# A change to a kernel

A Trainium2 kernel in raw Bass. Each change is traced through the code before it is run; then its result is given, and at the end why.

## The inputs

From the reference program:

~~~python
D_MODEL = 1024
BATCH = 1
SEQ = 512
DEPTH = 2
GRID_W = 64
CTX_LEN = 256
HEAD_DIM = 64
GLA_HEADS = 4
NA_HEADS = 6
SWA_HEADS = 6
SWA_KV_HEADS = 2
GLA_W = GLA_HEADS * HEAD_DIM
NA_W = NA_HEADS * HEAD_DIM
SWA_W = SWA_HEADS * HEAD_DIM
SWA_KV_W = SWA_KV_HEADS * HEAD_DIM
MIX_WIDTH = GLA_W + NA_W + SWA_W
GLA_RANK = 16
GLA_TAU = 16.0
GLA_CHUNK = 64
NA_KH = 8
NA_KW = 16
NA_QW = 16
NA_CB = NA_KW + NA_QW
SWA_WINDOW = 128
SWA_BLOCK = 128
ROPE_THETA = 10000.0
NORM_EPS = 1e-6
D_FF = -(-8 * D_MODEL // (3 * 256)) * 256
IN_SPLITS = (GLA_W, GLA_W, GLA_W, GLA_W, GLA_RANK, GLA_RANK, NA_W, NA_W, NA_W, SWA_W, SWA_KV_W, SWA_KV_W)
IN_WIDTH = sum(IN_SPLITS)
D_MIX = D_MODEL
ATT_HEADS = 8
ATT_HEAD_DIM = 64
ATT_WIDTH = ATT_HEADS * ATT_HEAD_DIM
MLSTM_HEADS = 4
MLSTM_HEAD_DIM = 128
MLSTM_WIDTH = MLSTM_HEADS * MLSTM_HEAD_DIM
Q_RANK = 256
N_IDX_HEADS = 8
IDX_DIM = 64
INDEX_TOPK = 256
Q_BLOCK = 128
MLSTM_CHUNK = 64
CONV_WIDTH = 4
EPS = 1e-6
IN_COLS = sum(IN_SPLITS_2)
def setup_inputs(seed=0):
    out = dict(first_inputs(seed))
    for name, value in second_inputs(seed + 1).items():
        if name != "x":
            out[name + "_2"] = value
    return out
def setup_inputs(seed=0):
    import zlib
    import numpy as np
    out = dict(_drawn_inputs(seed))
    spreads = {}
    factors = {'gla_norm': 3.992,
     'na_rpb': 24.297,
     'swa_sink': 64.0,
     'conv_b_2': 22.198,
     'b_igate_2': 64.0,
     'mlstm_out_norm_2': 4.411,
     'q_latent_norm_2': 5.448,
     'attn_out_norm_2': 5.861,
     'ffn_norm_post_2': 2.776}
    for name, (base, spread) in spreads.items():
        noise = np.random.default_rng([zlib.crc32(name.encode()), seed]).standard_normal(out[name].shape)
        drawn = base * np.exp(spread * noise) if base else spread * noise
        out[name] = jnp.asarray(drawn.astype(out[name].dtype))
    for name, factor in factors.items():
        out[name] = (out[name] * factor).astype(out[name].dtype)
    return out
~~~

## The kernel

This version passes the check below. Parts that the changes do not touch are left out, as marked.

~~~python
from contextlib import ExitStack
import numpy as np
import concourse.bass as bass
from concourse import mybir
F32 = mybir.dt.float32
F32R = mybir.dt.float32r
I32 = mybir.dt.int32
ALU = mybir.AluOpType
ACT = mybir.ActivationFunctionType
AX = mybir.AxisListType.X
PT = 128
D = 1024
KD = D // PT
CTX_T, LAT_T = 2, 4
# ... lines 15 to 17 left out
KF = FF // PT
NEG = -1.0e30
TAKEN = -3.0e38
EPS = 1e-6
# ... lines 22 to 95 left out
        self.ps, self.name, self.filled = ps, name, sems[name]
        self.emptied = {who: sems[n] for who, n in emptied.items()}
        self.past, self.count = [], {"a": 0, "d": 0}
# ... lines 99 to 105 left out
    def fill(self, pe, by):
        g = self._next(by)
        if g >= len(self.ps):
            who, n = self.past[g - len(self.ps)]
            pe.wait_ge(self.emptied[who], n)
        return self.ps[g % len(self.ps)]
    def free(self, pe, i):
        g = len(self.past) - 1
        while g >= 0 and g % len(self.ps) != i:
            g -= 1
        if g >= 0:
            who, n = self.past[g]
            pe.wait_ge(self.emptied[who], n)
# ... lines 119 to 124 left out
    def filled_so_far(self):
        return len(self.past)
    def emptied_by(self, who):
        return self.count[who]
# ... lines 129 to 133 left out
        for who in self.emptied:
            if self.count[who]:
                eng.wait_ge(self.emptied[who], self.count[who])
class Vectors:
    def __init__(self, second, nxt):
        self.second, self.rows = second, 1 if second else 2
        self.next = 66 if second else 32
        self.n_next = len(nxt["c"]) if nxt else 0
        self.count = self.next + 8 * self.n_next
        names = ("c", "c_ctx", "norm1", "norm2", "q_latent_norm", "conv_b", "conv_w")
        self.at = dict(zip(names, (0, None, 8, 16, 24, 26, 34) if second else (0, 8, 16, 24, None, None, None)))
    def loads(self, w, nxt, VR, BR, PO):
# ... lines 146 to 152 left out
        for q in range(4):
# ... lines 154 to 156 left out
            lane = slice(32 * q, 32 * q + 32)
            out.append((BR[lane, :].rearrange("p (c n) -> p c n", n=PT), quarter(w["b_mod"])))
            if self.second:
# ... lines 160 to 166 stand in the diff
    R = 1 if second else 2
    W = W2 if second else W1
    T0 = CTX_T if second else 0
    O0 = 0 if with_ctx else CTX_T
    IN_T, OUT_T = range(T0, NT), range(O0, NT)
# ... lines 172 to 178 left out
    XV = X.rearrange("p (t n) -> p t n", n=D)
    HH, HL = (T[n + ("_2" if second else "_1")].rearrange("p (k n) -> p k n", k=KD) for n in ("h_high", "h_low"))
# ... lines 181 to 189 left out
    XNV = P[:, XN:XN + NT * D].rearrange("p (t n) -> p t n", n=D)
    GOFF = CTX_T * PT if second else 0
    YBV = P[:, YB:YB + LAT_T * D].rearrange("p (t n) -> p t n", n=D)
    GBV = GB.rearrange("p (s r n) -> p s r n", s=2, r=2)
# ... lines 194 to 199 left out
    MT = SM[:, 272:272 + 32 * R].rearrange("p (s k r) -> p s k r", s=4, r=R)
    AT = SM[:, 336:336 + 16 * R].rearrange("p (s k r) -> p s k r", s=2, r=R)
    ssq, rstd = SM[:, 368:416], SM[:, 416:464]
    nm, rs, rr, fl = SM[:, 464:468], SM[:, 468:472], SM[:, 472:476], SM[:, 476:480]
    NMX, RSM, RCP, SNK = SM[:, 540:556], SM[:, 556:572], SM[:, 572:588], SM[:, 588:604]
    DEC = SM[:, 480:528].rearrange("p (d f c) -> p d f c", d=2, f=2)
    SINK, NSINK = SM[:, 528:534], SM[:, 534:540]
# ... lines 207 to 210 left out
    PF = SM[:, 780:784]
    ROPE = CN[:, C_ROPE:C_ROPE + 256].rearrange("p (t c f) -> p t c f", t=4, c=2)
    ones_col = CN[:, C_ONE:C_ONE + 1]
# ... lines 214 to 219 stand in the diff
    V_C, V_CC, V_N1, V_N2, V_QL, V_CB, V_CWT = (own.at[n] for n in ("c", "c_ctx", "norm1", "norm2", "q_latent_norm", "conv_b", "conv_w"))
# ... lines 221 to 228 left out
    def unit(src, k, n, split=True):
# ... lines 230 to 234 left out
    def cols(wt, a, n, k0, k1, split=True):
        unit(wt[:, a:a + n].rearrange("(k p) n -> p k n", p=PT)[:, k0:k1], k1 - k0, n, split)
    n_slots = 4 * len(chunks)
    beside_slot = [min(m, n_slots - 1 - (31 - m) // 2) for m in range(32)]
    for j, (a, n, _) in enumerate(chunks):
# ... lines 240 to 257 left out
    for m0, m1 in PARTS:
        for m in range(m0, m1):
            for n, a in w["gate_up"]:
# ... lines 261 to 264 left out
                    beside[len(weight_units) - 1] = [2 * m - 3 if first_of_two else 2 * m - 2]
# ... lines 266 to 273 stand in the diff
        n = W_IN2_FIRST if following["second"] else 428
        early_units = [(slots[i][:, 0:2 * n].rearrange("p (k n) -> p k n", n=n),
                        following["w"]["w_in"][:, 0:n].rearrange("(k p) n -> p k n", p=PT)[:, 2 * i:2 * i + 2]) for i in range(LAND)]
# ... lines 277 to 288 left out
    def norm_banks(which, free):
        return Banks([PS[i] for i in free], "turned%d" % which, S, {"d": "normed_low%d" % which})
# ... lines 291 to 400 left out
        first = [order[0][0], order[1][0]]
    YF = [A_K, A_K + 128, A_K + 256, A_K + 384, M_Q, M_Q + 128, M_Q + 256, M_Q + 384] if second else \
         [G_Q, G_Q + 128, N_Q, N_Q + 128, N_Q + 256, S_Q, S_Q + 128, S_Q + 256]
    def spans(tt):
        out = []
        if tt[0] < CTX_T:
            out.append((0, CTX_T * PT, R - 1))
        return out + [(CTX_T * PT, LAT_T * PT, 0)]
# ... lines 409 to 422 left out
    first_mod_release = []
# ... lines 424 to 430 stand in the diff
        if len(bank.shape) == 2:
            bank = bank.rearrange("p (n r c) -> p n r c", r=8, n=4)
        return bank, h.rearrange("p (r n c) -> p n r c", r=8, n=4)
    with nc.Block() as block:
        @block.tensor
        def _(pe):
            B = banks()
            mine = dict(part=0)
            def warm(n, i=None):
                if i is None:
                    i = len(B.past) % 8
                    B.free(pe, i)
                for _ in range(n):
                    pe.matmul(PS[i], ident, CN[:, C_TRI:C_TRI + 512], start=True, stop=True)
# ... lines 445 to 455 left out
            def part_used(mm):
                mm.then_inc(S["unit_part"], 1)
                mine["part"] += 1
# ... lines 459 to 481 stand in the diff
                        part_used(mm)
                    if after:
                        after(k // 2)
            def wait_normed(which, tt):
                pe.wait_ge(S["normed%d" % which], (len(tt) + 1) // 2)
                pe.wait_ge(S["normed_act%d" % which], len(tt) // 2)
            def turn_norm(T, tt, f):
                for a, cnt, r in spans(tt):
                    bank = T.fill(pe, "d")
                    for i in range(cnt // PT):
# ... lines 492 to 508 stand in the diff
                    by.append(by.pop(0))
                    for i in range(cnt // PT):
                        mm = pe.transpose(bank[:, i * PT:(i + 1) * PT], src(a // PT + i), ident)
                    mm.then_inc(S["filled"], 1)
# ... lines 513 to 563 left out
            if start_loads:
                warm(4)
                wait_normed(0, IN_T)
                for f in range(KD):
                    there[f] = turn_norm(B, IN_T, f)
# ... lines 569 to 579 stand in the diff
                    for f in (4 + 2 * slot, 5 + 2 * slot):
                        there[f] = turn_norm(turned0, IN_T, f)
# ... lines 582 to 875 left out
            def first_block():
                free = free_for_norm(B)
                T1 = norm_banks(1, free)
                for i in free:
# ... lines 880 to 886 stand in the diff
                    pe.wait_ge(S["normed_low1"], there[k])
                    for later, by in enumerate("ad"):
# ... lines 889 to 909 left out
            for m0, m1 in PARTS:
                ready = {}
                for m in range(m0, m1):
# ... lines 913 to 918 left out
                    for by in "ad":
                        wh, wl = next_unit()
                        for a, cnt, r in spans(OUT_T):
                            gate_up(B.fill(pe, by), wh, wl, a, cnt, range(KD)).then_inc(S["filled"], 1)
                        used()
                        if by == "d":
# ... lines 925 to 932 stand in the diff
                        pe.transpose(bank[:, 0:then.count], VR[0:then.count, :], ident[0:then.count, 0:then.count]).then_inc(S["filled"], 1)
# ... lines 934 to 943 left out
        def _(sp):
# ... lines 945 to 955 left out
            for j, (dst, src, _, _) in enumerate(weight_units):
# ... lines 957 to 985 left out
                for i in beside.get(j, ()) if nxt else ():
                    if i == 0:
                        sp.wait_ge(S["mod_room"], 1)
                        for d_, s_ in then_loads:
                            sp.dma_start(d_, s_).then_inc(S["then_loaded"], 16)
# ... lines 991 to 1001 stand in the diff
# ... lines 1002 to 1005 left out
            else:
                steps = [0]
                def step(ins):
                    steps[0] += 1
                    ins.then_inc(S["pool_step"], 1)
                    pool.wait_ge(S["pool_step"], steps[0])
# ... lines 1012 to 1044 left out
                for n in range(LAT_T):
                    pool.wait_ge(S["emptied_act"], n + 1)
                    rotate(QQ[:, n, :], n)
                    pool.sem_inc(S["query_rope"], 1)
# ... lines 1049 to 1054 stand in the diff
            steps = [0]
            def step(ins):
                steps[0] += 1
                ins.then_inc(S["act_step"], 1)
                act.wait_ge(S["act_step"], steps[0])
# ... lines 1060 to 1072 left out
            def modulate(which, tt, T, ff=range(KD)):
                if start_loads:
                    act.wait_ge(S["scales%d" % which], 1)
                for f in ff:
                    for a, cnt, r in spans(tt):
                        bank = T.share(act)
                        act.activation(HH[:, f, a - GOFF:a - GOFF + cnt], bank[:, 0:cnt], ACT.Identity, scale=AT[:, which, f, r:r + 1],
                                       bias=MT[:, 2 * which, f, r:r + 1]).then_inc(S["h_high"], 1)
                        n = mod_parts[which]
                        mod_parts[which] += 1
                        if f % 2:
                            act.wait_ge(T.emptied["d"], T.emptied_by("d") - 2)
                            act.activation(TMP[n % 2][:, 0:cnt], bank[:, 0:cnt], ACT.Identity, scale=AT[:, which, f, r:r + 1],
                                           bias=MT[:, 2 * which, f, r:r + 1]).then_inc(S["tmp_act"], 1)
            mod_parts = [0, 0]
            def roots(n):
# ... lines 1089 to 1107 stand in the diff
                act.sem_inc(S["out_squared"], 1)
            def residual_squares(j, i, t):
                act.wait_ge(S["x_half"], len(OUT_T) * j + i + 1)
                half = slice(512 * j, 512 * (j + 1))
                step(act.activation(XNV[:, t, half], XV[:, t, half], ACT.Square, accum_out=(SQ_LEFT, SQ_RIGHT)[j][:, i:i + 1]))
            def left_mean():
                n = len(OUT_T)
                step(act.activation(SQ_BIAS[:, 0:n], SQ_LEFT[:, 0:n], ACT.Identity, scale=1.0 / D, bias=eps_col))
# ... lines 1116 to 1118 left out
            def mixed_out():
# ... lines 1120 to 1147 left out
                if second:
                    for i, t in enumerate(OUT_T):
                        act.wait_ge(S["x_done"], i + 1)
                        step(act.activation(XNV[:, t, :], XV[:, t, :], ACT.Square, accum_out=SQ_X[:, i:i + 1]))
                        act.activation(R_X[:, i:i + 1], SQ_X[:, i:i + 1], ACT.Sqrt, scale=1.0 / D, bias=eps_col).then_inc(S["tile_root"], 1)
                    for i, t in enumerate(OUT_T):
# ... lines 1154 to 1166 stand in the diff
                    if bank is not None:
                        src, to = bank[:, 0:cnt], dst(a, cnt)
                        if blocks and cnt == 512:
                            src, to = (src.rearrange("p (r n c) -> p n r c", r=8, n=4), to.rearrange("p (n r c) -> p n r c", r=8, n=4))
# ... lines 1171 to 1209 left out
            def silu_rows(at, event, c32=SC32):
                out = c32.rearrange("p k (m r) -> p k m r", r=len(at))
                for r, v in enumerate(at):
# ... lines 1213 to 1219 stand in the diff
                silu_rows([V_C, V_CC], "silu_c", C_IN)
# ... lines 1221 to 1227 stand in the diff
                        for r in range(rows):
                            bank = B.empty(act, "a", "a")
                            copy_out(bank[:, :], GBV[:, s_, r, half * 512:(half + 1) * 512])
# ... lines 1231 to 1239 stand in the diff
                bank, q = side.empty(act, "a", "a"), relus[0]
# ... lines 1241 to 1380 left out
            for m0, m1 in PARTS:
# ... lines 1382 to 1397 left out
                        B.empty(act, "d", "a")
# ... lines 1399 to 1406 stand in the diff
                    if following and (half, m1) == (0, KF):
# ... lines 1408 to 1418 stand in the diff
            steps = [0]
            def step(ins):
                steps[0] += 1
                ins.then_inc(S["dve_step"], 1)
                dve.wait_ge(S["dve_step"], steps[0])
            def copy_out(bank, dst):
                dve.tensor_copy(dst, bank).then_inc(S["emptied_dve"], 1)
            nroot = [0]
            def inverse_root(n, width, dst=None):
                dve.tensor_scalar(ssq[:, 0:n], ssq[:, 0:n], 1.0 / width, EPS, ALU.mult, ALU.add).then_inc(S["mean_sq"], 1)
                nroot[0] += 1
                dve.wait_ge(S["root"], nroot[0])
                step(dve.reciprocal(rstd[:, 0:n], ssq[:, 0:n]))
            nsquared = [0]
# ... lines 1433 to 1451 stand in the diff
                nsplit[0] += 1
# ... lines 1453 to 1463 left out
            def modulate(which, tt, T, ff=range(KD)):
                for f in ff:
                    for a, cnt, r in spans(tt):
                        n = mod_parts[which]
                        bank, tmp = after_high(T), TMP[n % 2]
                        sem = T.emptied["d"]
                        if n >= 2:
                            dve.wait_ge(sem, T.emptied_by("d") - 2)
                        mod_parts[which] += 1
                        if f % 2:
                            from_act[0] += 1
                            dve.wait_ge(S["tmp_act"], from_act[0])
                        else:
                            step(dve.tensor_scalar(tmp[:, 0:cnt], bank[:, 0:cnt], AT[:, which, f, r:r + 1],
                                                   MT[:, 2 * which, f, r:r + 1], ALU.mult, ALU.add))
                        low(f, a, cnt, tmp[:, 0:cnt], sem)
# ... lines 1480 to 1525 left out
                    dve.tensor_tensor_reduce(to, src, u["bias"], -1.0, first, ALU.add, ALU.min, NMX[:, c:c + 1]).then_inc(S["mix_max"], 1)
# ... lines 1527 to 1568 left out
            def mlstm_attention():
# ... lines 1570 to 1601 left out
# ... lines 1602 to 1608 stand in the diff
                dve.tensor_copy(VT[:, 0:own.count], bank[:, 0:own.count]).then_inc(S["emptied_dve"], 1)
                dve.wait_ge(S["emptied_dve"], 1)
                dve.sem_inc(S["vectors"], 1)
# ... lines 1612 to 1618 left out
                dve.tensor_tensor(rows, rows, bank[:, 0:PT], ALU.add).then_inc(S["emptied_dve"], 1)
# ... lines 1620 to 1632 left out
            if start_loads:
# ... lines 1634 to 1640 stand in the diff
                dve.sem_inc(S["mod_rows"], 1)
# ... lines 1642 to 1645 left out
            def mod_scales(s_, of=own, mt=MT, at=AT):
# ... lines 1647 to 1651 left out
                if start_loads and of is own:
                    dve.sem_inc(S["scales%d" % s_], 1)
            if start_loads:
# ... lines 1655 to 1663 stand in the diff
# ... lines 1664 to 1679 left out
            def beside_projection(j, i):
# ... lines 1681 to 1684 left out
# ... lines 1685 to 1696 stand in the diff
                    step(dve.reciprocal(rstd[:, 0:LAT_T], ssq[:, 0:LAT_T]))
# ... lines 1698 to 1905 left out
                dve.tensor_copy(BC.rearrange("p t h -> p (t h)"), bank[:, 0:16]).then_inc(S["emptied_dve"], 1)
# ... lines 1907 to 1911 left out
                dve.tensor_scalar(TOP[0][:, 256:768], bank[0:4, :], 0.0, None, ALU.max).then_inc(S["emptied_dve"], 1)
# ... lines 1913 to 1920 left out
                dve.tensor_tensor(LF.rearrange("p t h -> p (t h)"), BC.rearrange("p t h -> p (t h)"), bank[:, 0:16], ALU.add).then_inc(S["emptied_dve"], 1)
# ... lines 1922 to 1932 left out
                    dve.tensor_tensor(to, src, high.bitcast(F32), ALU.subtract).then_inc(S["emptied_dve"], 1)
            def add_gated(which, bank, t, half, last):
                r = 1 if t < CTX_T else 0
                a = 512 * half
                dve.tensor_tensor(FT, bank[:, :], GBV[:, which, r, a:a + 512], ALU.mult).then_inc(S["emptied_dve"], 1)
                dve.wait_ge(S["emptied_dve"], B.emptied_by("d"))
                ins = dve.tensor_tensor(XV[:, t, a:a + 512], XV[:, t, a:a + 512], FT, ALU.add)
                if which == 0:
# ... lines 1941 to 1957 stand in the diff
                for t in OUT_T:
# ... lines 1959 to 1962 left out
                    y = YBV[:, t - CTX_T, 512 * half:512 * (half + 1)]
                    if more:
# ... lines 1965 to 1971 stand in the diff
                dve.wait_ge(S["out_squared"], LAT_T * j + i + 1)
                dve.tensor_tensor(YBV[:, i, half], bank[:, :], GBV[:, 0, 0, half], ALU.mult).then_inc(S["emptied_dve"], 1)
# ... lines 1974 to 1978 left out
                dve.scalar_tensor_tensor(x, YBV[:, i, :], R_POST[:, i:i + 1], x, ALU.mult, ALU.add).then_inc(S["x_done"], 1)
# ... lines 1980 to 1985 left out
                    dve.tensor_scalar(XNV[:, t, :], XV[:, t, :], R_X[:, i:i + 1], None, ALU.mult).then_inc(S["normed1"], 1)
# ... lines 1987 to 2023 left out
            for m0, m1 in PARTS:
# ... lines 2025 to 2041 left out
                        dve.tensor_tensor(GL[:, m - m0, at], FT[:, 0:cnt], GH[:, m - m0, at].bitcast(F32), ALU.subtract).then_inc(S["emptied_dve"], 1)
# ... lines 2043 to 2053 left out
                for half in range(2):
# ... lines 2055 to 2057 left out
                    if following and (half, m1) == (0, KF):
                        bank = B.empty(dve, "d", "d")
                        dve.tensor_copy(VT[:, 0:then.count], bank[:, 0:then.count]).then_inc(S["emptied_dve"], 1)
                        mod_columns(0, MT_THEN)
                        mod_columns(1, MT_THEN)
                        mod_scales(0, then, MT_THEN, AT_THEN)
# ... lines 2064 to 2071 stand in the diff
    at, g = 0, 0
    while at + units[at]["size"] <= i:
# ... lines 2074 to 2096 left out
def program(nc, a, out):
    with ExitStack() as stack:
        def sb(name, n, dt=F32):
            return stack.enter_context(nc.sbuf_tensor(name, [PT, n], dt))[:, :]
        at = {}
        T = dict(X=sb("x_res", NT * D))
# ... lines 2103 to 2105 left out
        T.update(W=sb("weights", LAND * UNIT), weights_high=sb("weights_high", 2 * UNIT, F32R),
                 weights_low=sb("weights_low", 2 * UNIT, F32R), C=sb("constants", C_N), G=sb("gates", 4 * D),
                 SM=sb("small", 928), PI=sb("positions_sb", 4, I32))
# ... lines 2109 to 2112 left out
        T["PSA"] = stack.enter_context(nc.psum_tensor("banks", [PT, 4096], F32))[:, :]
        T["PS"] = [T["PSA"][:, 512 * i:512 * (i + 1)] for i in range(8)]
        S = Semaphores(nc, stack)
        X, P = T["X"], T["P"]
        XV = X.rearrange("p (t n) -> p t n", n=D)
        def end_of_layer():
            nc.all_engine_barrier(sems_to_clear=S.all())
# ... lines 2120 to 2122 left out
        layers = []
# ... lines 2124 to 2137 left out
        for l in range(2):
# ... lines 2139 to 2142 left out
            w = dict(w_mod=mat("w_mod"), b_mod=row("b_mod"), c=b["c"], norm1=row("mix_norm_pre"), norm2=row("ffn_norm_pre"),
                     w_in=mat("w_in"), w_q_up=mat("w_q_up"), w_qidx_up=mat("w_qidx_up"), w_out=mat("w_out"),
                     w_down=mat("w_down"), gate=mat("w_gate_up"), gate_up=(("gate", 0), ("gate", FF)),
                     q_latent_norm=row("q_latent_norm"), conv_b=row("conv_b"), conv_w=mat("conv_w"),
                     post1=row("mix_norm_post"), post2=row("ffn_norm_post"), attn_out_norm=row("attn_out_norm"),
# ... lines 2148 to 2185 stand in the diff
    nc = bacc.Bacc("TRN2", target_bir_lowering=False, num_devices=1)
# ... lines 2187 to 2200 left out
    for l in range(2):
        args["v_na_%d" % l] = nc.dram_tensor("v_na_%d" % l, (LAT_T * PT, 384), F32, kind="Internal").ap()
# ... lines 2203 to 2206 left out
~~~

## The check

Each version is built for the chip and then run in the instruction-level simulator with its race detector on. The run must end, and the outputs must be finite and agree with the reference within bounds. A version can fail by a data race, a semaphore race, a deadlock, NaN or inf, wrong values, a read of memory that it has not written, or a refusal by the build. The simulator fills memory that was never written with NaN and refuses most reads of bytes that still belong to an earlier tile.

## Change 1, to the kernel above

~~~diff
--- before.py
+++ after.py
@@ -160,7 +160,7 @@
                 out += [(PO[lane, 256 * i:256 * (i + 1)].rearrange("p (c n) -> p c n", n=PT), quarter(w[n]))
                         for i, n in enumerate(("post1", "post2"))]
         return out
-def layer(nc, T, w, sems, second, with_ctx, nxt, start_loads=(), following=None, squares=False, squares_after=False):
+def layer(nc, T, w, sems, second, with_ctx, nxt, start_loads=(), following=None, squares=False, gained=None, rescaled=False, store=None):
     X, P, SC, WR, CN, GB, SM = T["X"], T["P"], T["SC"], T["W"], T["C"], T["G"], T["SM"]
     PS, PSA = T["PS"], T["PSA"]
     S = sems
@@ -214,6 +214,10 @@
     eps_col = CN[:, C_EPS:C_EPS + 1]
     SQ_LEFT, SQ_RIGHT, SQ_BIAS = SM[:, 784:790], SM[:, 792:798], SM[:, 800:806]
     R_POST, SQ_X, R_X = SM[:, 808:814], SM[:, 816:822], SM[:, 824:830]
+    SQ2_LEFT, SQ2_RIGHT, MEAN_SQ, SQ2_BIAS, R_FIRST = (SM[:, 832 + 8 * i:832 + 8 * i + LAT_T] for i in range(5))
+    GAIN = SC[:, 4096:4096 + D]
+    XGV = SC[:, 8192:12288].rearrange("p (t n) -> p t n", n=D)
+    YGV = SC[:, 4096:8192].rearrange("p (t n) -> p t n", n=D)
     PI32 = T["PI"]
     own = Vectors(second, nxt)
     then = Vectors(following["second"], following["nxt"]) if following else None
@@ -266,8 +270,8 @@
                 elif m and not first_of_two:
                     beside[len(weight_units) - 1] = ([0] if m == 1 else [m + 1] if m > m0 else []) + ([m + 2] if m == m1 - 1 else [])
         for half in range(2):
-            for k in range(m0, m1, 2):
-                cols(w["w_down"], 512 * half, 512, k, min(k + 2, m1))
+            for k, kn in pairs_of(m0, m1):
+                cols(w["w_down"], 512 * half, 512, k, kn)
     n_of = {j: s_ for s_, j in enumerate(split_of)}
     early_units = []
     if following:
@@ -424,7 +428,10 @@
     mod_release = []
     turn = "ad"
     normed_by = "dadd" if second else "daddad"[:len(OUT_T)]
+    normed0_by = "daddad"[:len(IN_T)]
     keeps = "aa" if second else turn
+    weighed_at = {}
+    last_filled = []
     def by_rows(f, bank, h):
         if second or not 2 <= f <= 4 or h.shape[-1] != 512:
             return bank, h
@@ -459,23 +466,24 @@
                 release.append(("unit_part", mine["part"]))
             def product(ah, al, tt, off, n, k0, k1, by, ready=None, B=B, after=None, behind=None, low="emptied_dve"):
                 out_banks = {}
-                for k in range(k0, k1, 2):
-                    kn = min(k + 2, k1)
+                for k, kn in pairs_of(k0, k1):
                     wh, wl = next_unit()
-                    if ready:
-                        pe.wait_ge(S[low], ready[kn - 1])
-                    for i, t in enumerate(tt):
-                        if k == k0:
-                            if behind:
-                                behind.free(pe, len(B.past) % 6)
-                            out_banks[t] = B.fill(pe, by(i))
-                        at = slice(t * PT - off[1], (t + 1) * PT - off[1])
-                        for kk in range(k, kn):
-                            for q, (x, wt) in enumerate(((ah, wh), (ah, wl), (al, wh))):
-                                mm = pe.matmul(out_banks[t][:, 0:n], x[:, kk - off[0], at], wt[:, kk - k, :],
-                                               start=(kk == k0 and q == 0), stop=(kk == k1 - 1 and q == 2))
-                        if kn == k1:
-                            mm.then_inc(B.filled, 1)
+                    for first in range(k, kn) if ready and k < 2 else (k,):
+                        last = first + 1 if ready and k < 2 else kn
+                        if ready:
+                            pe.wait_ge(S[low], ready[last - 1])
+                        for i, t in enumerate(tt):
+                            if first == k0:
+                                if behind:
+                                    behind.free(pe, len(B.past) % 6)
+                                out_banks[t] = B.fill(pe, by(i))
+                            at = slice(t * PT - off[1], (t + 1) * PT - off[1])
+                            for kk in range(first, last):
+                                for q, (x, wt) in enumerate(((ah, wh), (ah, wl), (al, wh))):
+                                    mm = pe.matmul(out_banks[t][:, 0:n], x[:, kk - off[0], at], wt[:, kk - k, :],
+                                                   start=(kk == k0 and q == 0), stop=(kk == k1 - 1 and q == 2))
+                            if last == k1:
+                                mm.then_inc(B.filled, 1)
                     if kn == k1:
                         release.append((B.name, B.filled_so_far()))
                     else:
@@ -492,17 +500,17 @@
                         mm = pe.transpose(bank[:, i * PT:(i + 1) * PT], XNV[:, a // PT + i, f * PT:(f + 1) * PT], ident)
                     mm.then_inc(T.filled, 1)
                 return T.emptied_by("d")
-            def turn_normed(T, ff):
-                to = {(f, a): T.fill(pe, "d") for f in ff for a, _, _ in spans(OUT_T)}
-                for i, t in enumerate(OUT_T):
-                    who = normed_by[i]
-                    pe.wait_ge(S["normed1" if who == "d" else "normed_act1"], normed_by[:i + 1].count(who))
+            def turn_normed(which, T, tt, by, ff):
+                to = {(f, a): T.fill(pe, "d") for f in ff for a, _, _ in spans(tt)}
+                for i, t in enumerate(tt):
+                    who = by[i]
+                    pe.wait_ge(S[("normed%d" if who == "d" else "normed_act%d") % which], by[:i + 1].count(who))
                     for f in ff:
-                        a = [a for a, _, _ in spans(OUT_T) if a <= t * PT][-1]
+                        a = [a for a, _, _ in spans(tt) if a <= t * PT][-1]
                         mm = pe.transpose(to[f, a][:, t * PT - a:(t + 1) * PT - a], XNV[:, t, f * PT:(f + 1) * PT], ident)
-                        if t == OUT_T[-1]:
-                            mm.then_inc(T.filled, len(spans(OUT_T)))
-                return [T.emptied_by("d") - len(spans(OUT_T)) * (len(ff) - 1 - i) for i in range(len(ff))]
+                        if t == tt[-1]:
+                            mm.then_inc(T.filled, len(spans(tt)))
+                return [T.emptied_by("d") - len(spans(tt)) * (len(ff) - 1 - i) for i in range(len(ff))]
             def turn_columns(src, by, tt=None):
                 for a, cnt, r in spans(tt or IN_T):
                     bank = B.fill(pe, by[0])
@@ -569,11 +577,11 @@
                 warm(3)
                 turned0 = B
             else:
-                if not squares:
-                    warm(5)
-                wait_normed(0, IN_T)
                 turned0 = norm_banks(0, range(4, 8))
-                for f in range(4):
+                ahead = 4 // len(spans(IN_T))
+                for f, low_done in enumerate(turn_normed(0, turned0, IN_T, normed0_by, range(ahead))):
+                    there[f] = low_done
+                for f in range(ahead, 4):
                     there[f] = turn_norm(turned0, IN_T, f)
             def turn_beside(slot):
                 if not start_loads and slot < 2:
@@ -880,7 +888,7 @@
                     B.free(pe, i)
                 there = {}
                 ahead = 4 // len(spans(OUT_T))
-                for f, low_done in enumerate(turn_normed(T1, range(ahead))):
+                for f, low_done in enumerate(turn_normed(1, T1, OUT_T, normed_by, range(ahead))):
                     there[f] = low_done
                 both = []
                 for k in range(KD):
@@ -925,8 +933,11 @@
                             ready[m] = B.emptied_by("d")
                         for i in mods_of(m, by):
                             mod_beside(i)
+                if m1 == KF:
+                    last_filled.append(B.filled_so_far())
                 for half in range(2):
                     product(GH, GL, OUT_T, (m0, GOFF), 512, m0, m1, lambda i: "d", ready)
+                    weighed_at[half] = B.emptied_by("d") - len(OUT_T)
                     if following and (half, m1) == (0, KF):
                         pe.wait_ge(S["then_loaded"], n_then)
                         bank = B.fill(pe, "d")
@@ -991,11 +1002,19 @@
                     else:
                         sp.wait_ge(S["filled"], mod_release[i - 1])
                     sp.dma_start(SLM[0], mod_source(nxt["w_mod"], i)).then_inc(S["mod_landed"], 16)
+            if gained is not None:
+                sp.wait_ge(S["filled"], last_filled[0])
+                sp.dma_start(GAIN, gained.broadcast_to([PT, D])).then_inc(S["gain_loaded"], 16)
             for i, (dst, src) in enumerate(early_units):
                 unit_free(sp, max(j for j in range(len(weight_units)) if j % LAND == i))
                 sp.dma_start(dst, src).then_inc(S["early"], 16)
             if early_units:
                 sp.wait_ge(S["early"], 16 * LAND)
+            if store is not None:
+                for i, t in enumerate(OUT_T):
+                    sp.wait_ge(S["x_final"], i + 1)
+                    sp.dma_start(store[:, i, :], XV[:, t, :]).then_inc(S["stored"], 16)
+                sp.wait_ge(S["stored"], 16 * len(OUT_T))
         @block.gpsimd
         def _(pool):
             if not second:
@@ -1049,6 +1068,11 @@
                 pool.wait_ge(S["mix_out"], group_of(units, len(units) - 1) + 1)
                 pool.memset(VA[:, :, :, 128:129], 1.0).then_inc(S["v_ones"], 1)
                 pool.tensor_copy(VA[:, :, :, 0:128], PW[:, :, M_V:M_V + 512].rearrange("p t (h e) -> p t h e", e=128)).then_inc(S["v_ones"], 1)
+                for j in range(2):
+                    half = slice(512 * j, 512 * (j + 1))
+                    for i in range(LAT_T):
+                        pool.wait_ge(S["emptied_dve"], weighed_at[j] + i + 1)
+                        pool.tensor_tensor(YGV[:, i, half], YBV[:, i, half], GBV[:, 1, 0, half], ALU.mult).then_inc(S["y_gained"], 1)
         @block.scalar
         def _(act):
             B = banks()
@@ -1089,19 +1113,18 @@
                 nroot[0] += 1
                 act.wait_ge(S["mean_sq"], nroot[0])
                 act.activation(ssq[:, 0:n], ssq[:, 0:n], ACT.Sqrt).then_inc(S["root"], 1)
-            def norm(which, tt):
+            def norm(tt):
+                if not squares:
+                    for i, t in list(enumerate(tt))[1::2]:
+                        ins = act.activation(XNV[:, t, :], XV[:, t, :], ACT.Square, accum_out=ssq[:, i:i + 1])
+                    ins.then_inc(S["squared"], 1)
+                    roots(len(tt))
+                    act.wait_ge(S["inverse0"], 1)
                 for i, t in enumerate(tt):
-                    if which:
-                        act.wait_ge(S["x_done"], i + 1)
-                    if which or i % 2 and not squares:
-                        ins = act.activation(XNV[:, t, :], XV[:, t, :], ACT.Square, accum_out=ssq[:, i:i + 1])
-                if which or not squares:
-                    ins.then_inc(S["squared"], 1)
-                roots(len(tt))
-                act.wait_ge(S["inverse%d" % which], 1)
-                for i, t in enumerate(tt):
-                    if i % 2:
-                        act.activation(XNV[:, t, :], XV[:, t, :], ACT.Copy, scale=rstd[:, i:i + 1]).then_inc(S["normed_act%d" % which], 1)
+                    if normed0_by[i] == "a":
+                        x = XGV[:, t - CTX_T, :] if rescaled else XV[:, t, :]
+                        r = R_X[:, i:i + 1] if squares else rstd[:, i:i + 1]
+                        act.activation(XNV[:, t, :], x, ACT.Copy, scale=r).then_inc(S["normed_act0"], 1)
             def product_squares(j, i):
                 bank = B.share(act)
                 step(act.activation(P[:, 512 * i:512 * (i + 1)], bank[:, :], ACT.Square, accum_out=(SQ_LEFT, SQ_RIGHT)[j][:, i:i + 1]))
@@ -1154,13 +1177,53 @@
                         if normed_by[i] == "a":
                             normed_tile(i, t)
                 split()
-            def output_squares(junk):
-                for t in range(LAT_T):
+            def last_squares(j):
+                for i, t in enumerate(OUT_T):
                     B.empty(act, "d", "a")
-                    act.wait_ge(S["emptied_dve"], B.emptied_by("d"))
-                    ins = act.activation(junk[:, D * t:D * (t + 1)], YBV[:, t, :], ACT.Square, accum_out=ssq[:, t:t + 1])
-                ins.then_inc(S["squared"], 1)
-                roots(LAT_T)
+                    if second:
+                        act.wait_ge(S["emptied_dve"], B.emptied_by("d"))
+                        last_square(YBV[:, i], j, i, (SQ_LEFT, SQ_RIGHT)[j])
+                        if j:
+                            act.activation(R_POST[:, i:i + 1], SQ_RIGHT[:, i:i + 1], ACT.Sqrt, scale=1.0 / D,
+                                           bias=SQ_BIAS[:, i:i + 1]).then_inc(S["last_root"], 1)
+                    elif gained is None or not j:
+                        act.wait_ge(S["x_last"], len(OUT_T) * j + i + 1)
+                        last_square(XV[:, t], j, i, (SQ_LEFT, SQ_RIGHT)[j])
+                        if gained is not None:
+                            act.wait_ge(S["x_gained"], i + 1)
+                            last_square(XGV[:, i], j, i, SQ2_LEFT)
+                        if j:
+                            act.activation(R_X[:, i:i + 1], SQ_RIGHT[:, i:i + 1], ACT.Sqrt, scale=1.0 / D,
+                                           bias=SQ_BIAS[:, i:i + 1]).then_inc(S["end_root"], 1)
+                if not j:
+                    if gained is not None:
+                        act.activation(SQ2_LEFT, SQ2_LEFT, ACT.Copy, scale=1.0 / D)
+                    left_mean()
+            def last_square(src, j, i, to):
+                half = slice(512 * j, 512 * (j + 1))
+                step(act.activation(SC[:, 512 * i:512 * (i + 1)], src[:, half], ACT.Square, accum_out=to[:, i:i + 1]))
+            def gained_roots():
+                for i0 in (0, 2):
+                    two = slice(i0, i0 + 2)
+                    for i in (i0, i0 + 1):
+                        act.wait_ge(S["x_last"], LAT_T + i + 1)
+                        last_square(XV[:, OUT_T[i]], 1, i, SQ_RIGHT)
+                    for i in (i0, i0 + 1):
+                        step(act.activation(MEAN_SQ[:, i:i + 1], SQ_RIGHT[:, i:i + 1], ACT.Identity, scale=1.0 / D, bias=SQ_BIAS[:, i:i + 1]))
+                        step(act.activation(SQ2_BIAS[:, i:i + 1], MEAN_SQ[:, i:i + 1], ACT.Identity, scale=EPS, bias=SQ2_LEFT[:, i:i + 1]))
+                    for i in (i0, i0 + 1):
+                        act.wait_ge(S["x_gained"], LAT_T + i + 1)
+                        last_square(XGV[:, i], 1, i, SQ2_RIGHT)
+                        act.activation(R_X[:, i:i + 1], SQ2_RIGHT[:, i:i + 1], ACT.Sqrt, scale=1.0 / D,
+                                       bias=SQ2_BIAS[:, i:i + 1]).then_inc(S["end_root"], 1)
+            def tile_roots():
+                for i, t in enumerate(OUT_T):
+                    act.wait_ge(S["x_final"], i + 1)
+                    if i < len(OUT_T) - 1:
+                        step(act.activation(SC[:, 0:D], XV[:, t, :], ACT.Square, accum_out=SQ_X[:, i:i + 1]))
+                    else:
+                        act.wait_ge(S["x_squared"], 1)
+                    act.activation(R_X[:, i:i + 1], SQ_X[:, i:i + 1], ACT.Sqrt, scale=1.0 / D, bias=eps_col).then_inc(S["end_root"], 1)
             def columns(dst, by, tt=None, scale=1.0, blocks=False):
                 for a, cnt, r in spans(tt or IN_T):
                     bank = B.empty(act, by, "a")
@@ -1213,7 +1276,7 @@
                     ins = act.activation(out[:, :, :, r], VT[:, v:v + 8].unsqueeze(2).broadcast_to([PT, KD, 32 // len(at)]), ACT.Silu)
                 ins.then_inc(S[event], 1)
             if not start_loads:
-                norm(0, IN_T)
+                norm(IN_T)
             else:
                 act.wait_ge(S["vectors"], 1)
                 B.empty(act, "d", "a")
@@ -1221,7 +1284,7 @@
                 for _ in range(8):
                     B.empty(act, "d", "a")
                 act.wait_ge(S["x_loaded"], 32)
-                norm(0, IN_T)
+                norm(IN_T)
             def mod_gates(which, rows):
                 for s_ in which:
                     for half in range(2):
@@ -1231,9 +1294,13 @@
             if start_loads:
                 B.empty(act, "d", "a")
             split()
+            turned0 = B if start_loads else norm_banks(0, range(4, 8))
+            if not start_loads:
+                modulate(0, IN_T, turned0, range(2))
             split()
-            turned0 = B if start_loads else norm_banks(0, range(4, 8))
-            modulate(0, IN_T, turned0, range(KD if start_loads else 4))
+            modulate(0, IN_T, turned0, range(KD) if start_loads else range(2, 4))
+            if rescaled:
+                act.activation(R_FIRST, MEAN_SQ, ACT.Sqrt).then_inc(S["first_root"], 1)
             def kept(dst, src, scale=1.0, func=ACT.Copy):
                 act.activation(dst, src, func, scale=scale).then_inc(S["side_kept"], 1)
             def relu_beside(n):
@@ -1399,8 +1466,10 @@
                 for half in range(2):
                     for k in range(m0, m1, 2):
                         ahead()
-                    if second and half and m1 == KF:
-                        output_squares(SC[:, 0:LAT_T * D])
+                    if half and m1 == KF:
+                        act.activation(nm[:, 0:1], ones_col, ACT.Sqrt)
+                    if m1 == KF:
+                        last_squares(half)
                     else:
                         for _ in OUT_T:
                             B.empty(act, "d", "a")
@@ -1408,11 +1477,10 @@
                         for _ in range(3):
                             B.empty(act, "d", "a")
                         mod_gates(range(1), then.rows)
-            if squares_after:
-                act.activation(nm[:, 0:1], ones_col, ACT.Sqrt)
-                for i, t in enumerate(OUT_T):
-                    act.wait_ge(S["x_final"], i + 1)
-                    act.activation(SC[:, D * i:D * (i + 1)], XV[:, t, :], ACT.Square, accum_out=ssq[:, i:i + 1])
+            if gained is not None:
+                gained_roots()
+            elif second and store is None:
+                tile_roots()
         @block.vector
         def _(dve):
             B = banks()
@@ -1433,19 +1501,25 @@
             def squared():
                 nsquared[0] += 1
                 dve.wait_ge(S["squared"], nsquared[0])
-            def norm(which, tt):
-                if which:
-                    dve.wait_ge(S["x_done"], len(tt))
-                elif not squares:
+            def norm(tt):
+                if not squares:
                     for i, t in list(enumerate(tt))[::2]:
                         ins = dve.tensor_tensor_reduce(XNV[:, t, :], XV[:, t, :], XV[:, t, :], 1.0, 0.0, ALU.mult, ALU.add, ssq[:, i:i + 1])
                     step(ins)
-                if which or not squares:
                     squared()
-                inverse_root(len(tt), D)
-                dve.sem_inc(S["inverse%d" % which], 1)
-                for i, t in list(enumerate(tt))[::2]:
-                    dve.tensor_scalar(XNV[:, t, :], XV[:, t, :], rstd[:, i:i + 1], None, ALU.mult).then_inc(S["normed%d" % which], 1)
+                    inverse_root(len(tt), D)
+                    dve.sem_inc(S["inverse0"], 1)
+                for i, t in enumerate(tt):
+                    if normed0_by[i] == "d":
+                        x = XGV[:, t - CTX_T, :] if rescaled else XV[:, t, :]
+                        r = R_X[:, i:i + 1] if squares else rstd[:, i:i + 1]
+                        dve.tensor_scalar(XNV[:, t, :], x, r, None, ALU.mult).then_inc(S["normed0"], 1)
+            def rescale(i):
+                if i == 0:
+                    dve.wait_ge(S["first_root"], 1)
+                    step(dve.reciprocal(R_FIRST, R_FIRST))
+                for k in (i, i + 1):
+                    dve.tensor_scalar(XV[:, CTX_T + k, :], XGV[:, k, :], R_FIRST[:, k:k + 1], None, ALU.mult)
             nsplit, nhigh = [0], [0]
             def split():
                 s_ = nsplit[0]
@@ -1602,7 +1676,7 @@
                 output(ML_H - 1)
                 dve.wait_ge(S["ml_out"], ML_H)
             if not start_loads:
-                norm(0, IN_T)
+                norm(IN_T)
             else:
                 dve.wait_ge(S["small"], n_small)
                 bank = B.empty(dve, "d", "d")
@@ -1634,7 +1708,7 @@
                 for i in range(4):
                     add_rows(B, S["emptied_dve"], i // 2)
                 dve.wait_ge(S["x_loaded"], 32)
-                norm(0, IN_T)
+                norm(IN_T)
                 for i in range(4, 8):
                     add_rows(B, S["emptied_dve"], i // 2)
                 dve.wait_ge(S["emptied_dve"], B.emptied_by("d"))
@@ -1655,9 +1729,11 @@
                 mod_columns(0)
                 mod_scales(0)
             split()
+            turned0 = B if start_loads else norm_banks(0, range(4, 8))
+            if not start_loads:
+                modulate(0, IN_T, turned0, range(2))
             split()
-            turned0 = B if start_loads else norm_banks(0, range(4, 8))
-            modulate(0, IN_T, turned0, range(KD if start_loads else 4))
+            modulate(0, IN_T, turned0, range(KD) if start_loads else range(2, 4))
             def all_modulated():
                 turned0.all_emptied(dve)
                 dve.sem_inc(S["h_ready"], 1)
@@ -1685,12 +1761,16 @@
                 slot = 4 * j + i
                 if slot == 3:
                     angles()
+                    if rescaled:
+                        rescale(0)
                 elif slot == 4:
                     for k in range(LAT_T):
                         c = pr(CTX_T + k, A_C, 256)
                         ins = dve.tensor_tensor_reduce(QQI[0][:, 0:256], c, c, 1.0, 0.0, ALU.mult, ALU.add, ssq[:, k:k + 1])
                         step(ins)
                     dve.tensor_scalar(ssq[:, 0:LAT_T], ssq[:, 0:LAT_T], 1.0 / 256, EPS, ALU.mult, ALU.add).then_inc(S["mean_sq"], 1)
+                    if rescaled:
+                        rescale(2)
                 elif slot == 5:
                     nroot[0] += 1
                     dve.wait_ge(S["root"], nroot[0])
@@ -1941,17 +2021,24 @@
                     ins.then_inc(S["x_half"], 1)
                     halves[0] += 1
                     dve.wait_ge(S["x_half"], halves[0])
-                    return
-                step(ins)
-                if half == 1 and last:
-                    dve.sem_inc(S["x_final"], 1)
-            def add_normed(which):
-                dve.wait_ge(S["emptied_dve"], B.emptied_by("d"))
-                squared()
-                inverse_root(LAT_T, D)
-                for t in range(LAT_T):
-                    step(dve.scalar_tensor_tensor(YBV[:, t, :], YBV[:, t, :], rstd[:, t:t + 1], GBV[:, which, 0, :], ALU.mult, ALU.mult))
-                    dve.tensor_tensor(XV[:, CTX_T + t, :], XV[:, CTX_T + t, :], YBV[:, t, :], ALU.add).then_inc(S["x_done" if which == 0 else "x_final"], 1)
+                elif last:
+                    ins.then_inc(S["x_last"], 1)
+                    lasts[0] += 1
+                    dve.wait_ge(S["x_last"], lasts[0])
+                    if gained is not None:
+                        dve.wait_ge(S["gain_loaded"], 16)
+                        dve.tensor_tensor(XGV[:, t - CTX_T, a:a + 512], XV[:, t, a:a + 512], GAIN[:, a:a + 512], ALU.mult).then_inc(S["x_gained"], 1)
+                else:
+                    step(ins)
+            def last_tile(i):
+                x = XV[:, CTX_T + i, :]
+                dve.wait_ge(S["last_root"], i + 1)
+                step(dve.reciprocal(R_POST[:, i:i + 1], R_POST[:, i:i + 1]))
+                dve.wait_ge(S["y_gained"], LAT_T + i + 1)
+                dve.scalar_tensor_tensor(x, YGV[:, i, :], R_POST[:, i:i + 1], x, ALU.mult, ALU.add).then_inc(S["x_final"], 1)
+                if i == LAT_T - 1 and store is None:
+                    dve.wait_ge(S["x_final"], LAT_T)
+                    dve.tensor_tensor_reduce(SC[:, D:2 * D], x, x, 1.0, 0.0, ALU.mult, ALU.add, SQ_X[:, i:i + 1]).then_inc(S["x_squared"], 1)
             def outputs(which, half, more=False, last=False):
                 if more:
                     dve.wait_ge(S["emptied_dve"], B.emptied_by("d"))
@@ -1965,7 +2052,11 @@
                         dve.tensor_tensor(y, y, bank[:, :], ALU.add).then_inc(S["emptied_dve"], 1)
                     else:
                         copy_out(bank[:, :], y)
-            halves = [0]
+                    if last and half and t > OUT_T[0]:
+                        last_tile(t - 1 - CTX_T)
+                if second and last and half:
+                    last_tile(LAT_T - 1)
+            halves, lasts = [0], [0]
             def weighed_tile(j, i):
                 bank = B.share(dve)
                 half = slice(512 * j, 512 * (j + 1))
@@ -2064,8 +2155,12 @@
                         mod_scales(1, then, MT_THEN, AT_THEN)
                         for _ in range(2 * then.rows):
                             B.empty(dve, "a", "d")
-            if second:
-                add_normed(1)
+            if following:
+                dve.wait_ge(S["end_root"], len(OUT_T))
+                dve.reciprocal(R_X[:, 0:len(OUT_T)], R_X[:, 0:len(OUT_T)])
+def pairs_of(k0, k1):
+    odd = (k1 - k0) % 2
+    return [(k0, k0 + 1)] * odd + [(k, k + 2) for k in range(k0 + odd, k1, 2)]
 def n_fifth(units, i):
     return sum(u["n"] > 512 for u in units[1:i:2])
 def group_of(units, i):
@@ -2148,38 +2243,12 @@
                      mlstm_out_norm=row("mlstm_out_norm"), b_igate=row("b_igate"), b_fgate=row("b_fgate"),
                      positions=b["positions"])
             layers.append(dict(w=w, second=True, nxt=dict(w_mod=b["w_mod"][1], c=[b["c"]]) if l == 0 else None))
-        for l in range(2):
-            layer(nc, T, layers[l]["w"], S, False, l == 0, layers[l]["nxt"], start if l == 0 else (), layers[l + 1], l == 1, True)
+        gain = a["final_norm"].rearrange("(a n) -> a n", a=1)
+        tiles_out = out.rearrange("a (t p) n -> p (a t) n", p=PT)
+        for l in range(4):
+            layer(nc, T, layers[l]["w"], S, l >= 2, l == 0, layers[l]["nxt"], start if l == 0 else (), layers[l + 1] if l < 3 else None,
+                  squares=l > 0, gained=gain if l == 1 else None, rescaled=l == 2, store=tiles_out if l == 3 else None)
             end_of_layer()
-        ssq, rstd = T["SM"][:, 368:372], T["SM"][:, 416:420]
-        gain = P[:, 0:D]
-        with nc.Block() as block:
-            @block.sync
-            def _(sp):
-                sp.dma_start(gain, a["final_norm"].rearrange("(a n) -> a n", a=1).broadcast_to([PT, D])).then_inc(S["small"], 16)
-            @block.vector
-            def _(dve):
-                dve.tensor_scalar(ssq, ssq, 1.0 / D, EPS, ALU.mult, ALU.add).then_inc(S["mean_sq"], 1)
-                dve.wait_ge(S["root"], 1)
-                dve.reciprocal(rstd, ssq).then_inc(S["dve_step"], 1)
-                dve.wait_ge(S["dve_step"], 1)
-                dve.wait_ge(S["small"], 16)
-                for t in range(LAT_T):
-                    x = XV[:, CTX_T + t, :]
-                    dve.scalar_tensor_tensor(x, x, rstd[:, t:t + 1], gain, ALU.mult, ALU.mult)
-            @block.scalar
-            def _(act):
-                act.wait_ge(S["mean_sq"], 1)
-                act.activation(ssq, ssq, ACT.Sqrt).then_inc(S["root"], 1)
-        end_of_layer()
-        for l in (2, 3):
-            layer(nc, T, layers[l]["w"], S, True, False, layers[l]["nxt"], (), layers[l + 1] if l == 2 else None, l == 3, l == 2)
-            end_of_layer()
-        with nc.Block() as block:
-            @block.sync
-            def _(sp):
-                sp.dma_start(out.rearrange("a (t p) n -> p (a t) n", p=PT), XV[:, CTX_T:]).then_inc(S["stored"], 16)
-                sp.wait_ge(S["stored"], 16)
 def kernel(**inputs):
     import concourse.bacc as bacc
     from concourse.bass_utils import run_bass_kernel_spmd
~~~

### Trace

1. The diff, hunk by hunk.
 - `layer` signature: `squares_after` goes; `gained`, `rescaled` and `store` come.
 - New views: SM columns 832 to 868; SC at 4096 and 8192 (`GAIN`, `YGV`, `XGV`).
 - `w_down` units are cut by `pairs_of`.
 - `normed0_by = "daddad"[:len(IN_T)]`, `weighed_at` and `last_filled` are added.
 - `product` splits early pairs; `turn_normed` becomes general and serves norm 0 where `start_loads` is empty.
 - PE records `last_filled` and `weighed_at`; SP loads `GAIN` and stores output tiles; Pool writes `YGV`.
 - ScalarE: new `norm`, `last_squares`, `gained_roots` and `tile_roots`; `modulate` is interleaved with `split`.
 - VectorE: new `norm`, `rescale`, `add_gated` and `last_tile`, and a closing reciprocal of `R_X`.
 - Driver: one loop of four layers; the separate final-norm blocks go.

2. SM views. `SM[:, 832 + 8 * i:832 + 8 * i + LAT_T]` for i = 0..4 ends at 868, and SM has 928 columns. They start above `R_X`, which ends at 830, so they overlap none of the printed views.

3. `pairs_of`. For (0, 7) it gives (0,1), (1,3), (3,5), (5,7): four units, as `range(0, 7, 2)` does. The loader and `product` use the same function, and the `ahead()` loops run the same number of times. In `product` with `ready` and k < 2, pair (0,2) becomes first = 0, last = 1, then first = 1, last = 2. The bank is filled at `first == k0`, and `last == k1` still fires once per tile. This agrees.

4. The gain algebra. The first final norm gives x·g·r with r² = 1/(m + eps). The next norm then divides x·g by sqrt(mean((xg)²) + eps·(m + eps)). `SQ2_BIAS` is `MEAN_SQ`·EPS plus the scaled `SQ2_LEFT`, and the Sqrt adds `SQ2_RIGHT`/D. The formula matches. `R_FIRST` is sqrt of `MEAN_SQ`, later inverted by `step(dve.reciprocal(R_FIRST, R_FIRST))`.

5. Norm 0 on the producing engines. In layer 0, `second` is False, so T0 = 0. With CTX_T = 2 and LAT_T = 4, `IN_T` has 6 tiles and `normed0_by` is "daddad". VectorE runs `if normed0_by[i] == "d"` at i = 0, 2, 3, 5, so `normed0` gets 4 increments. ScalarE runs `if normed0_by[i] == "a"` at i = 1, 4, so `normed_act0` gets 2 increments. The former code gave ScalarE `if i % 2`, i = 1, 3, 5, which was 3, and VectorE `[::2]`, also 3.

6. Who waits on those counts? Layers 1 to 3 go through `turn_normed(0, turned0, IN_T, normed0_by, ...)`. There `by[:i + 1].count(who)` ends at 4 and 2 for layer 1. For the four tiles of a second layer, "dadd" ends at 3 and 1. These agree with the producers.

7. Layer 0 is called with `start if l == 0 else ()`, so the other branch is taken. Its lines are outside every hunk: `if start_loads: warm(4); wait_normed(0, IN_T)`, followed by `turn_norm(B, IN_T, f)` for each f. Does the unchanged `wait_normed` accept the new division of tiles? It reads:
 - `pe.wait_ge(S["normed%d" % which], (len(tt) + 1) // 2)`: 7 // 2 = 3, met by 4 increments.
 - `pe.wait_ge(S["normed_act%d" % which], len(tt) // 2)`: 6 // 2 = 3, against only 2 increments.

 ScalarE calls `norm(IN_T)` once in the layer, after `act.wait_ge(S["x_loaded"], 32)`. The only printed increment of `normed_act0` is the one in `norm`, under `normed0_by[i] == "a"`. The count therefore stops at 2.

8. Might `start` be empty, so that the branch is never taken? The same condition is what makes the first layer run `act.wait_ge(S["vectors"], 1)` and wait for `x_loaded`, which are the loads of X itself; without it, layer 0 would norm an X that nobody had loaded in the printed lines. The list's construction is left out, but its role is plain from those waits.

9. Consequence. PE stops at `normed_act0 >= 3` before transposing any normed tile in layer 0. The wait precedes `turn_norm`, so B's banks for the transposes never fill. ScalarE and VectorE then wait in `modulate` through `T.share(act)` and `after_high(T)`. Neither engine can go back to give a third increment. The semaphores are cleared only at `end_of_layer`, which PE cannot reach. No schedule changes these counts.

10. Remaining places, briefly.
 - Pool's `weighed_at[j] + i + 1` is the count before the product plus the tile, and VectorE alone raises `emptied_dve` in the printed lines, so the threshold is right.
 - `last_tile` waits for `y_gained` at LAT_T + i + 1, which covers half 0 entirely and tile i of half 1.
 - `end_root` totals 6, 4 and 4 in layers 0, 1 and 2, matching `len(OUT_T)`.
 - The VectorE junk at `SC[:, D:2 * D]` follows ScalarE's writes there through `last_root` reaching 4.
 - Whether the SC columns from 4096 up are free at each of these moments rests on left-out layouts; nothing printed decides it.
 - SP issues `GAIN` after the last weight unit while VectorE waits for it in half 0; whether landing slots suffice depends on the left-out `PARTS` and `LAND`.

11. Weighing. The SC reuse and the `GAIN` wait are possible concerns in later layers. The count of step 7 is met first, in layer 0, on every schedule: a wait for 3 on a semaphore that receives 2. Before that point the loads that VectorE and ScalarE use are awaited, and `norm` orders the tiles that both write through `squared` and `inverse0`, so nothing printed fails earlier. The forecast is that the tensor engine hangs at `wait_normed(0, IN_T)` and the run ends in a deadlock.

Verdict before the run: it deadlocks (chance of passing: 3 in 100).

### Result

The version deadlocked.

~~~text
DeadlockException: Deadlock detected!
simulate(): machine quiescent with 19 timeline(s) still parked — deadlock:
  core 0 I-214: parked on SemWait { wait: SyncWait { sync_type: semaphore, id: 112, ant_name: Some("normed_act0"), wait_mode: sem_ge_imm, wait_value: Some(3), wait_reg: None }, receive_overhead_ns: 12 }
  core 0 I-7250: parked on SemWait { wait: SyncWait { sync_type: semaphore, id: 116, ant_name: Some("side"), wait_mode: sem_ge_imm, wait_value: Some(1), wait_reg: None }, receive_overhead_ns: 0 }
  core 0 I-7636: parked on SemWait { wait: SyncWait { sync_type: semaphore, id: 162, ant_name: Some("h_ready"), wait_mode: sem_ge_imm, wait_value: Some(1), wait_reg: None }, receive_overhead_ns: 35 }
  core 0 I-7659: parked on SemWait { wait: SyncWait { sync_type: semaphore, id: 100, ant_name: Some("filled"), wait_mode: sem_ge_imm, wait_value: Some(11), wait_reg: None }, receive_overhead_ns: 8 }
[cut]
~~~

## Trying a fix

Step 7 found this fault. The message's first entry, I-214 on `normed_act0` with wait_value 3, is the tensor engine's `len(tt) // 2` in `wait_normed`, against two increments from "daddad". A repair can take both thresholds from the producers' strings. The list is cut after four entries.

~~~diff
--- before.py
+++ after.py
@@ -492,6 +492,7 @@
                         after(k // 2)
             def wait_normed(which, tt):
-                pe.wait_ge(S["normed%d" % which], (len(tt) + 1) // 2)
-                pe.wait_ge(S["normed_act%d" % which], len(tt) // 2)
+                by = (normed0_by, normed_by)[which][:len(tt)]
+                pe.wait_ge(S["normed%d" % which], by.count("d"))
+                pe.wait_ge(S["normed_act%d" % which], by.count("a"))
             def turn_norm(T, tt, f):
                 for a, cnt, r in spans(tt):
~~~

For the six tiles of layer 0 the waits become 4 on `normed0` and 2 on `normed_act0`, exactly what the two engines give, so every normed tile is ready before its transpose. No increment or storage is added. The remaining risk is a second fault hidden so far in later layers: the reuse of SC for `GAIN`, `XGV` and `YGV`, or the wait on `gain_loaded`. That risk is moderate; a pass is more likely. Chance of passing: 72 in 100.

The patched version passed the check.

The run confirms that waits of 4 and 2 let layer 0 pass and that no second fault failed the check; the patched version was not run on a chip. The patch cures the fault, adds no order that the division of tiles does not need, and gives up nothing of the change. Its choice of `normed_by` for norm 1 is not proven: no printed call uses it. Calling `turn_normed` for each f in the `start_loads` branch was another place to mend; it was not tried.

## Why change 1 failed

The deciding rule comes from the code: a wait's threshold must not exceed the increments that its producers issue. Before the change `if i % 2` and `[::2]` gave three each, which is what the fixed halves of six tiles ask for.

A chip would be harmed too (not run): the Trainium skill's page on debugging hangs lists an unsatisfiable semaphore wait as a cause of kernel hangs.

The trace in hindsight. The forecast before the first run was right. Steps 5 and 7 decided it, and both hold. Step 9 fits the message: in the `start_loads` branch ScalarE passes one, eight and one banks of B before `modulate`, so the first bank of the transposes is the eleventh, and the message shows a wait for 11 on `filled`. The banks of `add_rows`, which VectorE runs around `norm(IN_T)`, come earlier in that order; the body of `after_high` is left out, so VectorE's own wait in `modulate` is not printed. Step 8 rested on the left-out construction of `start`; the message settles it, since the wait for 3 was reached. The SC reuse and the `GAIN` wait, left open in step 10, stand in the patched version as well, which passed the simulator; that settles nothing about the chip.

To carry over. When a change redistributes tiles between two engines, recount each engine's increments against every wait on those semaphores, including a helper outside the diff whose threshold is a fixed half of the tiles and which only one branch calls.
